# Two-layer conditioned trunk of attention, state-space scan, pooling and gated feed-forward

A Trainium2 kernel in Tile, and a series of changes to it. Each change is traced through the code, then its result is given.

For each of two layers the kernel normalises and modulates `x`, computes attention, a chunked state-space scan and a pooling branch, and adds their projection back to `x`; a gated feed-forward part follows. Matrix products run on the tensor engine, those of the projections with operands split into a high and a low part, while the vector, scalar and GPSIMD engines do the casts, sums and activations. The feed-forward up-projection runs as 22 units over halved operands: seven block products per unit accumulate in PSUM, with weights drawn through the tag ring `RING`, and `finish` stores each gated result to `act_d`. The down-projection then reloads these in groups through `acts` and adds them to `x`. Slots of the tagged pools, tracked data dependencies and a few explicit edges order the work.

## The inputs

The reference program's inputs, by name, type and shape:

~~~text
x: float32 [1, 1024, 1024]
c: float32 [1, 1024]
positions: int32 [1, 1024]
ada_w: float32 [2, 1024, 6144]
ada_b: float32 [2, 6144]
norm1_g: float32 [2, 1024]
w_in: float32 [2, 1024, 2568]
ssd_conv_w: float32 [2, 4, 1024]
ssd_conv_b: float32 [2, 1024]
ssd_dt_bias: float32 [2, 8]
ssd_a_log: float32 [2, 8]
ssd_d: float32 [2, 8]
ssd_norm_g: float32 [2, 512]
pool_w: float32 [2, 4, 64, 64]
pool_scale: float32 [2, 256]
w_out: float32 [2, 1024, 1024]
norm2_g: float32 [2, 1024]
ffn_up: float32 [2, 1024, 5632]
ffn_conv_w: float32 [2, 3, 5632]
ffn_conv_b: float32 [2, 5632]
ffn_down: float32 [2, 2816, 1024]
final_g: float32 [1024]
~~~

## The kernel

This version passes the check below. Parts that the changes do not touch are left out, as marked.

~~~python
import math
from contextlib import ExitStack
import concourse.bass as bass
import concourse.tile as tile
from concourse import mybir
from concourse._compat import with_exitstack
F32 = mybir.dt.float32
F32R = mybir.dt.float32r
I32 = mybir.dt.int32
AF = mybir.ActivationFunctionType
ALU = mybir.AluOpType
PSUM = bass.MemoryType.PSUM
T = 1024
D = 1024
L = 2
EPS = 1e-6
NFF = 22
GROUPS = (4, 4, 4, 4, 2, 4)
ORDER = ("a1 A1 B0 a1 A1 C0 a3 A1 a2 A2 X0 A2 a3 A1 a1 X1 A1 a2 b1 z0 b2 s1 A1 B1 A1 b1 s1 b2 s1 A1 s1 b2 z1 "
         "s1 A1 b1 s3 b4 C1 A2 s1 A1 X3 A1 X2 A3 u0 m1 t1 A2 m1 t1 A1 t1 u1 A1 z2 p0 p1 o t1 z3 t2 x q1 t2 y "
         "q3 n1 v0 q3 n1 q1 v1")
START = "x0 x1 c0 h0 w0 S0 S1 C0 R0 R1 H0 X0 M0 c1 h1 w1 C1 H1 N1"
WP4 = 8 * 132
RING = ("ex",) * 6 + ("pm", "pt") * 2 + ("xd", "bc", "th") * 2
CUTS = ((0, 512, 1024), (0, 512, 1024), (0, 512, 768, 1024))
_COLS = [("n1g", 8), ("n2g", 8), ("adab", 48), ("cw", 32), ("cb", 8), ("sng", 4), ("psc", 2),
         ("dsk", 4), ("dtb", 8), ("alog", 8)]
_OFF = {}
# ... lines 29 to 32 left out
NPAR = _n
CH_B = (4, 8)
CH_C = (5, 9)
CH_XS = (6, 7, 10, 11)
CH_Z = (12, 13, 14, 15)
CH_U = (16, 17)
@with_exitstack
def tile_trunk(ctx, tc, xT_d, c_d, ck_d, adas_d, pos_d, par_d, pff_d, fg_d, adaw_d, win_d, wv_d, poolw_d, wout_d, up_d, down2_d, down_d,
# ... lines 41 to 45 left out
    const = ctx.enter_context(tc.tile_pool(name="const", bufs=1))
    hp = ctx.enter_context(tc.tile_pool(name="hp", bufs=16))
    iop = ctx.enter_context(tc.tile_pool(name="iop", bufs=16))
    p4p = ctx.enter_context(tc.tile_pool(name="p4p", bufs=3))
    p2p = ctx.enter_context(tc.tile_pool(name="p2p", bufs=3))
    rawp = ctx.enter_context(tc.tile_pool(name="rawp", bufs=2))
    whp = ctx.enter_context(tc.tile_pool(name="whp", bufs=4))
    wlp = ctx.enter_context(tc.tile_pool(name="wlp", bufs=4))
    smp = ctx.enter_context(tc.tile_pool(name="smp", bufs=2))
    psA = ctx.enter_context(tc.tile_pool(name="psA", bufs=2, space=PSUM))
    psB = ctx.enter_context(tc.tile_pool(name="psB", bufs=4, space=PSUM))
    drp = ctx.enter_context(tc.tile_pool(name="drp", bufs=1, space=bass.MemoryType.DRAM))
    nosync = mybir.DependencyInfo(mybir.DependencyClass.NoSync, mybir.DependencyReason.DATA)
    def after(ins, dep, info=nosync):
        if dep is not None:
            tc.add_manual_dep(ins.ins, dep.ins.name, info, reason="order of the phases")
        return ins
    def ht(name):
        return hp.tile([128, T], F32R, tag="h", name=name)
    def io(name, dt=F32):
        return iop.tile([128, T], dt, tag="io", name=name)
    def p4(name, dt=F32, n=T):
        return p4p.tile([128, WP4], dt, tag="p4", name=name)[:, 0:n]
    def p2(name, tag, bufs):
        return p2p.tile([128, 512], F32, tag=tag, name=name, bufs=bufs)
    def pa(name):
        return psA.tile([128, T], F32, tag="pa", name=name)
    def pb(name, tag):
        return psB.tile([128, 512], F32, tag=tag, name=name, bufs=2 if tag == "ps" else 1)
    def sm(name, n, tag=None, bufs=None):
        return smp.tile([128, n], F32, tag=tag or name, name=name, bufs=bufs or 1)
    HALF = (slice(0, 512), slice(512, 1024))
    PARTS = [[slice(a, b) for a, b in zip(p, p[1:])] for p in CUTS]
    ident = const.tile([128, 128], F32, name="ident")
    tri = const.tile([128, 128], F32, name="tri")
    ones = const.tile([128, 128], F32, name="ones")
    neg = const.tile([128, 512], F32, name="neg")
    crow = const.tile([128, 40], F32, name="crow")
    fg = const.tile([128, 8], F32, name="fg")
    eps = const.tile([128, 1], F32, name="eps")
    cact = const.tile([128, D], F32, name="cact")
    ccol = const.tile([128, 8], F32, name="ccol")
    par = [const.tile([128, NPAR], F32, name=f"par{l}") for l in range(L)]
    mod = [const.tile([128, 48], F32, name=f"mod{l}") for l in range(L)]
    mod2 = const.tile([128, 8], F32, name="mod2")
    acol = [const.tile([128, 16], F32, name=f"acol{l}") for l in range(L)]
# ... lines 92 to 97 left out
    def P(l, key, i=0, n=1):
        o = _OFF[key] + i
        return par[l][:, o:o + n]
# ... lines 101 to 103 left out
    def ada_col(l, j, take=None):
        for i in range(2):
            r = take("araw") if take else rawp.tile([128, 528], F32, tag="raw", name="araw")[:, 0:512]
            nc.sync.dma_start(r, adaw_d[l, j, :, HALF[i]])
            dve.scalar_tensor_tensor(r, r, 1.0, cact[:, HALF[i]], ALU.mult, ALU.mult,
                                     accum_out=mod[l][:, j:j + 1] if i == 0 else mod2[:, j % 8:j % 8 + 1])
        if j % 8 == 7:
            s = slice(j - 7, j + 1)
            dve.tensor_tensor(mod[l][:, s], mod[l][:, s], mod2, op=ALU.add)
            ada_fin(l, j // 8, 0, 8)
    def ada_fin(l, part, k, n):
        s = slice(part * 8 + k, part * 8 + k + n)
        dve.tensor_tensor(mod[l][:, s], mod[l][:, s], P(l, "adab", part * 8 + k, n), op=ALU.add)
        if part in (1, 4):
            w = (0 if part == 1 else 8) + k
            dve.scalar_tensor_tensor(acol[l][:, w:w + n], mod[l][:, s], 1.0,
                                     P(l, "n1g" if part == 1 else "n2g", k, n), ALU.add, ALU.mult)
    def wcast(raw, n):
        hi = whp.tile([128, 528], F32R, tag="wh", name="whi")
        lo = wlp.tile([128, 528], F32R, tag="wl", name="wlo")
        act.copy(hi[:, 0:n], raw)
        dve.tensor_tensor(lo[:, 0:n], raw, hi[:, 0:n].bitcast(F32), op=ALU.subtract)
        return hi, lo
    def wload(src, n):
        return [wcast(wraw(src[:, i * n:(i + 1) * n], n), n) for i in range(2)]
    def vweights(l):
        return wload(wv_d[l, 0], 528) + wload(wv_d[l, 1], 528)
    def table(dep):
        return after(nc.scalar.preload_act_table_set("natural_log_exp_and_others"), dep)
    def rstd_from(ss_ps, n, out, tmp, tab):
        after(act.activation(out, ss_ps, AF.Ln, bias=eps, scale=1.0 / n), tab)
        act.activation(out, out, AF.Exp, scale=-0.5)
        dve.scalar_tensor_tensor(tmp, out, -0.5 / n, out, ALU.mult, ALU.mult)
        dve.scalar_tensor_tensor(tmp, ss_ps, n * EPS, tmp, ALU.add, ALU.mult)
        dve.scalar_tensor_tensor(out, tmp, 1.5, out, ALU.add, ALU.mult)
    def square_add(acc, t, first, eng=dve):
        if first:
            return act.activation(acc, t, AF.Square)
        sq = p2("sq", "nh", 3)[:, 0:acc.shape[-1]]
        r = act.activation(sq, t, AF.Square)
        eng.tensor_tensor(acc, acc, sq, op=ALU.add)
        return r
    def rstd(acc, n, tab):
        w = acc.shape[-1]
        ps = pb("ssps", "pt")[:, 0:w]
        mm(ps, ones, acc, start=True, stop=True)
        rs = p2("rs", "nr", 2)[:, 0:w]
        rstd_from(ps, n, rs, acc, tab)
        return rs
    def rstd_begin(acc, n, tag, tab):
        nb = acc.shape[-1] // 128
        ps = pa("ssps")[:, 0:512] if tag == "pa" else pb("ssps", tag)
        for b in range(nb):
            mm(ps[:, b:b + 1], acc[:, b * 128:(b + 1) * 128], ones[:, 0:1], start=True, stop=True)
        r, t = sm("rcol", 4, bufs=2), sm("rtmp", 4, bufs=2)
        rstd_from(ps[:, 0:nb], n, r[:, 0:nb], t[:, 0:nb], tab)
        return ps, r, nb
    def rstd_spread(ps, r, nb):
        for b in range(nb):
            spread_last[0] = mm(ps[:, b * 128:(b + 1) * 128], r[:, b:b + 1].to_broadcast([128, 128]), ident, start=True, stop=True)
        return ps[:, 0:nb * 128]
    spread_last = [None]
    def modulate(l, which, k, hs, rs, hi, lo):
        t = p2("ht", "nh", 3)[:, 0:rs.shape[-1]]
        dve.scalar_tensor_tensor(t, x[k][:, hs], acol[l][:, which * 8 + k:which * 8 + k + 1], rs, ALU.mult, ALU.mult)
        j = (24 if which else 0) + k
        shc = mod[l][:, j:j + 1]
        act.activation(hi[k][:, hs], t, AF.Identity, bias=shc)
        dve.scalar_tensor_tensor(lo[k][:, hs], t, shc, hi[k][:, hs].bitcast(F32), ALU.add, ALU.subtract)
    def htiles(name):
        t = [(ht(f"{name}h"), ht(f"{name}l")) for _ in range(8)]
        return [a for a, _ in t], [b for _, b in t]
    def gemm(ps, w, hi, lo, s, kk):
        n = len(w)
        for i in range(n):
            (wh, wl), k = w[i], kk[i]
            mm(ps, wh, hi[k][:, s], start=i == 0, stop=False)
            mm(ps, wh, lo[k][:, s], start=False, stop=False)
            mm(ps, wl, hi[k][:, s], start=False, stop=i == n - 1)
    def cols(hi, lo, n):
        return [(hi[:, k * 128:(k + 1) * 128], lo[:, k * 128:(k + 1) * 128]) for k in range(n)]
    def chunk_w(src):
        return [w for hi, lo in wload(src, 512) for w in cols(hi, lo, 4)]
    def proj_half(w, ps, hi, lo, hf):
        gemm(ps[:, HALF[hf]], w, hi, lo, HALF[hf], range(8))
    def proj(src, hi, lo, name, begun=None):
        if begun:
            w, ps = begun
        else:
            w, ps = chunk_w(src), pa(name)
            proj_half(w, ps, hi, lo, 0)
        proj_half(w, ps, hi, lo, 1)
        return ps
    def wspare(raw, p4s):
        if p4s:
            t = p4("wkeep", F32R)
            hi, lo = t[:, 0:512], t[:, 512:1024]
        else:
            hi, lo = [p2p.tile([128, 512], F32R, tag="th", name="wkeep", bufs=2)[:] for _ in range(2)]
        act.copy(hi, raw)
        dve.tensor_tensor(lo, raw, hi.bitcast(F32), op=ALU.subtract)
        return cols(hi, lo, 4)
    def wraw(src, n):
        raw = rawp.tile([128, 528], F32, tag="raw", name="wraw")
        nc.sync.dma_start(raw[:, 0:n], src)
        return raw[:, 0:n]
# ... lines 210 to 284 left out
    posi = smp.tile([128, 64], I32, tag="dtsp", name="posi", bufs=1)
    nc.scalar.dma_start(posi, pos_d)
    trig_d = drp.tile([2, 8, 2, T], F32, name="trig_d")
    rope_d = drp.tile([128, T], F32, name="rope_d")
# ... lines 289 to 292 left out
    x_d = drp.tile([8, 128, T], F32, name="x_d")
    def rope_table(dep):
# ... lines 295 to 300 left out
        MAGIC = 1.5 * 2.0 ** 23
# ... lines 302 to 309 left out
        PI_ = 3.1415925
# ... lines 311 to 319 left out
    def mixer_start(l, hi, lo, wv):
        vs = [io(f"V{i}")[:].rearrange("p (b n) -> p b n", n=256) for i in range(2)]
        return {"l": l, "h": (hi, lo), "w": wv, "V": vs, "dt": sm("dtt", 64)}
# ... lines 323 to 344 left out
    def layer(l, hi, lo, end, st):
# ... lines 346 to 350 left out
        def qkproj(ch):
            ps = proj(win_d[l, ch], hi, lo, f"qk{ch}", st.get(ch))
            q = io(f"qk{ch}")
            act.copy(q, ps)
            qk[ch] = q
        def rope(j):
            R = p4("R")
            at = [(qk[2 * j + i][48:80], 32 * i) for i in range(2)]
            for t, p in at:
                nc.gpsimd.dma_start(R[p:p + 32], t)
                for i in range(2):
                    nc.gpsimd.dma_start(R[64 + p + i:96 + p:2], t[1 - i::2])
            dve.tensor_tensor(R, R, rt, op=ALU.mult)
            dve.tensor_tensor(R[0:64], R[0:64], R[64:128], op=ALU.add)
            for t, p in at:
                nc.gpsimd.dma_start(t, R[p:p + 32])
# ... lines 367 to 387 left out
        VX = io("VX")
        vx = VX[:].rearrange("p (r n) -> p r n", r=4)
        v_d = drp.tile([T, 256], F32, name=f"v_d{l}")
# ... lines 391 to 395 left out
        def vdiag(j):
            VY = io("VY")
            vy = VY[:].rearrange("p (i r n) -> p i r n", i=2, r=4)
            for hh in range(2):
                pr = slice(64 * hh, 64 * hh + 64)
                nc.gpsimd.memset(vy[pr, :, :, 64 - 64 * hh:128 - 64 * hh], 0.0)
                for i in range(2):
                    src = v_d[512 * i * (1 - hh):512 * i * (1 - hh) + 256].rearrange("(q r) n -> q r n", r=4)
                    c = (2 * j + hh) * 64
                    nc.scalar.dma_start(vy[pr, i, :, 64 * hh:64 * hh + 64], src[:, :, c:c + 64])
            return vy
# ... lines 407 to 436 left out
        acs_d = drp.tile([8, 2, 512], F32, name=f"acs_d{l}")
# ... lines 438 to 463 left out
        def softmax(S, spans, stats, P):
            nm = sm("nm", 4, bufs=3)
            for c, (a, b, m, mx, ls) in enumerate(spans):
                dve.tensor_tensor_reduce(P[:, a:b], S[:, a:b], neg[:, m:m + b - a], 1.0, -3e38, ALU.add, ALU.max, mx)
            nv = nm[:, 0:len(spans)]
            dve.tensor_scalar(nv if len(stats.shape) == 2 else nv.rearrange("p (t h) -> p t h", h=2), stats, -0.125, None,
                              op0=ALU.mult)
            for c, (a, b, m, mx, ls) in enumerate(spans):
                act.activation(P[:, a:b], P[:, a:b], AF.Exp, bias=nm[:, c:c + 1], scale=0.125, accum_out=ls)
        def attention(j):
            qq, kk, ql = stack(j)
            vy = vdiag(j)
            OF, OT, OL = p4("OF", n=WP4), p4("OT", n=WP4), p4("OL", n=WP4)
# ... lines 477 to 482 left out
            for r in range(4):
                S = pb("S", "ps")
                P = p2("P", "pm", 2)
# ... lines 486 to 496 left out
                PT = p2("PT", "pt", 2)
                act.copy(PT, tp)
                O = pb("O", "po")
# ... lines 500 to 507 left out
            o_d = drp.tile([T, 132], F32, name=f"o_d{l}{j}")
# ... lines 509 to 511 left out
            for i in range(8):
                k0, n = max(i - 1, 0) * 128, min(i + 1, 2) * 128
                qs = slice(i * 128, i * 128 + 128)
                S = pb("S", "ps")
                P = p2("P", "pm", 2)
# ... lines 517 to 526 left out
                PT = p2("PT", "pt", 2)
                act.copy(PT[:, 0:2 * n], tp[:, 0:2 * n])
                O = pb("O", "po")
# ... lines 530 to 538 left out
            M = sm("M", 16).rearrange("p (b h) -> p b h", h=2)
            W = sm("W", 32).rearrange("p (i b h) -> p i b h", i=2, h=2)
            Z = sm("Z", 32).rearrange("p (i b h) -> p i b h", i=2, h=2)
# ... lines 542 to 555 left out
            for hf in range(2):
                bs = slice(4 * hf, 4 * hf + 4)
                dve.tensor_tensor(ol[:, bs, 0:128], ol[:, bs, 0:128], ot[:, bs, 0:128], op=ALU.add)
                tp = pb("oTp", "pt")
                for b in range(4):
                    nc.tensor.transpose(tp[:, b * 128:(b + 1) * 128], ol[:, 4 * hf + b, 0:128], ident)
                act.copy(oT[j][:, HALF[hf]], tp)
        def convsilu(ch, cc, name):
            ps = proj(win_d[l, ch], hi, lo, name)
            acc = io(name)
            act.activation(acc, ps, AF.Identity, bias=cwh[:, 32 + cc:33 + cc], scale=cwh[:, 24 + cc:25 + cc])
            for s in (1, 2, 3):
                w = cwh[:, (3 - s) * 8 + cc:(3 - s) * 8 + cc + 1]
                dve.scalar_tensor_tensor(acc[:, s:T], ps[:, 0:T - s], w, acc[:, s:T], ALU.mult, ALU.add)
            for hf in range(2):
                th = p2("th", "th", 2)
                act.activation(th, acc[:, HALF[hf]], AF.Tanh)
                dve.scalar_tensor_tensor(acc[:, HALF[hf]], th, 1.0, acc[:, HALF[hf]], ALU.add, ALU.mult)
            return acc
        def zsilu(j):
            ps = proj(win_d[l, CH_Z[j]], hi, lo, f"z{j}")
            z = io(f"z{j}")
            for hf in range(2):
                hs = HALF[hf]
                th = p2("th", "th", 2)
                act.activation(th, ps[:, hs], AF.Tanh, scale=0.5)
                dve.scalar_tensor_tensor(z[:, hs], th, 1.0, ps[:, hs], ALU.add, ALU.mult)
            return z
        def ssd_chunk(g, c, Bt, Ct, xs, H):
            cs = slice(c * 128, (c + 1) * 128)
            h4 = slice(g * 4, g * 4 + 4)
            pr = pb("pr", "ps")
            mm(pr[:, 0:128], Bt[:, cs], Ct[:, cs], start=True, stop=True)
            nc.tensor.transpose(pr[:, 128:256], Bt[:, cs], ident)
            for j in range(2):
                nc.tensor.transpose(pr[:, 256 + j * 128:384 + j * 128], xs[j][:, cs], ident)
            cb = smp.tile([128, 256], F32, tag="cb", name="cb", bufs=2)
            dve.tensor_tensor(cb[:, 0:128], pr[:, 0:128], tri, op=ALU.mult)
            act.copy(cb[:, 128:256], pr[:, 128:256])
            xd = smp.tile([128, 2, 4, 64], F32, tag="xd", name="xd", bufs=2)
            p4h = pr[:, 256:512].rearrange("p (h e) -> p h e", h=4)
            dve.tensor_tensor(xd[:, 0], p4h, dt3[:, c, h4].unsqueeze(2).to_broadcast([128, 4, 64]), op=ALU.mult)
            bc = smp.tile([128, 512], F32, tag="bc", name="bc", bufs=2)
            nc.gpsimd.dma_start(bc, acs_d[c, g:g + 1].to_broadcast([128, 512]))
            bc4 = bc[:].rearrange("p (j h n) -> p j h n", j=2, h=2)
            E = p2("E", "nr", 2)
            E3 = E[:, 0:256].rearrange("p (j n) -> p j n", j=2)
            Lm = p2("Lm", "nh", 3)
            L3 = Lm[:].rearrange("p (h n) -> p h n", h=4)
            for h in range(4):
                act.activation(L3[:, h], bc[:, h * 128:(h + 1) * 128], AF.Relu, scale=-1.0,
                               bias=acs[:, c * 8 + g * 4 + h:c * 8 + g * 4 + h + 1])
            if c > 0:
                for hh in range(2):
# ... lines 610 to 614 left out
            if c < 7:
                dve.tensor_tensor(xd[:, 1], xd[:, 0], ds3[:, c, h4].unsqueeze(2).to_broadcast([128, 4, 64]), op=ALU.mult)
                st = pb("st", "pt")
                mm(st[:, 0:256], cb[:, 128:256], xd[:, 1].rearrange("p h e -> p (h e)"), start=True, stop=True)
                Hn = smp.tile([128, 256], F32, tag="H", name=f"H{g}", bufs=2)
                if c == 0:
                    act.copy(Hn, st[:, 0:256])
                else:
# ... lines 623 to 625 left out
                    dve.tensor_tensor(Hn, Hn, st[:, 0:256], op=ALU.add)
            Yp = pb("Yp", "po")
            for h in range(4):
                p0 = 64 * (h % 2)
                mm(Yp[p0:p0 + 64, (h // 2) * 128:(h // 2) * 128 + 128], xd[:, 0, h, :],
                             Lm[:, h * 128:(h + 1) * 128], start=True, stop=True)
            if c > 0:
                for j in range(2):
                    mm(Yp[:, 256 + j * 128:384 + j * 128], H[:, j * 128:(j + 1) * 128], Ct[:, cs], start=True, stop=True)
            yo = Yp[:, 0:256]
            if c > 0:
# ... lines 637 to 643 left out
        def ssd_norm(g):
            Y = xs[2 * g:2 * g + 2]
            for j in range(2):
                dve.scalar_tensor_tensor(Y[j], Y[j], 0.5, z[g * 2 + j], ALU.mult, ALU.mult)
            for hf in range(2):
                hs = HALF[hf]
                acc = p2("acc", "nr", 2)[:]
                for j in range(2):
                    sq = square_add(acc, Y[j][:, hs], j == 0)
# ... lines 653 to 655 left out
                yield
        def split(src, h_, l_, halves=(0, 1)):
            for hf in halves:
                act.copy(h_[:, HALF[hf]], src[:, HALF[hf]])
                dve.tensor_tensor(l_[:, HALF[hf]], src[:, HALF[hf]], h_[:, HALF[hf]].bitcast(F32), op=ALU.subtract)
            return h_, l_
        def pool_in(cc):
            ps = proj(win_d[l, CH_U[cc]], hi, lo, f"u{cc}")
            u = io(f"u{cc}")
            act.copy(u, ps)
            return u
        def pool(cc, u):
            s = p4("ps0")
            act.copy(s[:, 0:1], u[:, 0:1])
            dve.tensor_tensor(s[:, 1:T], u[:, 1:T], u[:, 0:T - 1], op=ALU.add)
            def dbl(src, w, p0):
                o = p4("ps1")
                act.copy(o[p0:128, 0:w], src[p0:128, 0:w])
                dve.tensor_tensor(o[p0:128, w:T], src[p0:128, w:T], src[p0:128, 0:T - w], op=ALU.add)
                return o
            if cc == 0:
                res = [(s, 0), (dbl(s, 2, 64), 64)]
            else:
                s = dbl(s, 2, 0)
                s = dbl(s, 4, 0)
                res = [(s, 0), (dbl(s, 8, 64), 64)]
            for gi, (r, p0) in enumerate(res):
                w = (2, 4, 8, 16)[cc * 2 + gi]
                pp = slice(p0, p0 + 64)
# ... lines 685 to 689 left out
                dve.tensor_tensor(pd[pp, 0:16], e[pp], u[pp, 0:16], op=ALU.subtract)
            h_, l_ = ht("plh"), ht("pll")
            pw = p2("pw", "th", 2)[:, 0:128]
            nc.scalar.dma_start(pw, poolw_d[l, cc])
            for hf in range(2):
                pp_ = pb("plp", "pt")
                mm(pp_, pw, pd[:, HALF[hf]], start=True, stop=True)
                sc = P(l, "psc", cc)
                act.activation(h_[:, HALF[hf]], pp_, AF.Identity, scale=sc)
                dve.scalar_tensor_tensor(l_[:, HALF[hf]], pp_, sc, h_[:, HALF[hf]].bitcast(F32), ALU.mult, ALU.subtract)
            return h_, l_
        todo = [p * 8 + k for p in (2, 4, 3) for k in range(8)] if l == 0 else []
        oT = [None, None]
        Bt, Ct, xs, z, us = [None] * 2, [None] * 2, [None] * 4, [None] * 4, [None] * 2
        def ssd(g):
            H = None
            for c in range(8):
                H = ssd_chunk(g, c, Bt[g], Ct[g], xs[2 * g:2 * g + 2], H)
                yield
        def project(t):
            g, i = int(t[1]), t[0]
            if i == "B":
                Bt[g] = convsilu(CH_B[g], 4 + g, f"B{g}")
            elif i == "C":
                Ct[g] = convsilu(CH_C[g], 6 + g, f"C{g}")
            elif i == "X":
                xs[g] = convsilu(CH_XS[g], g, f"xs{g}")
            elif i == "z":
                z[g] = zsilu(g)
            else:
                us[g] = pool_in(g)
        def take(it, n):
            for _ in range(n):
                next(it, None)
        steps = {"a": attention(0), "b": attention(1), "s": ssd(0), "t": ssd(1), "m": ssd_norm(0), "n": ssd_norm(1)}
        pl, x = [], []
        for t in ORDER.split():
# ... lines 727 to 734 left out
            elif t == "x":
                for k in range(8):
                    x.append(io(f"xx{l}_{k}"))
                    nc.scalar.dma_start(x[k], x_src[k])
            elif t[0] == "p":
                pl.append(pool(int(t[1]), us[int(t[1])]))
            elif t == "o":
                sp = [split(o, ht("oh"), ht("ol")) for o in oT]
                steps["q"] = accum_group(wout_d[l, 0], pl + sp, 16, l)
            elif t == "y":
                yh = [io("yh", F32R) for _ in range(4)]
                yl = [io("yl", F32R) for _ in range(2)] + [ht("yl") for _ in range(2)]
                for j in range(2):
                    split(xs[j], yh[j], yl[j])
# ... lines 749 to 752 left out
    def ffn(l, ys, end):
        nonlocal x
        xf_d = drp.tile([8, 128, T], F32, name=f"xf_d{l}")
        act_d = [drp.tile([128, T], F32, name=f"act_d{l}_{f}") for f in range(NFF)]
        H0, H1 = HALF
        dsh = sm("dsh", 4)
        dve.tensor_tensor(dsh, mod[l][:, 28:32], mod[l][:, 24:28], op=ALU.subtract)
        acol2 = lambda k: acol[l][:, 8 + k:9 + k]
        sh2 = lambda k: mod[l][:, 24 + k:25 + k]
        ops = {n: [None] * 4 for n in ("B11", "B21", "B22", "T1", "T2", "T3", "T4")}
        ring = [0]
        def wr(name, dt=F32):
            ring[0] += 1
            t = RING[(ring[0] - 1) % len(RING)]
            return (smp if t in ("xd", "bc") else p2p).tile([128, 512], dt, tag=t, name=name, bufs=RING.count(t))[:]
        def both(t):
            return t[:, H0], t[:, H1]
        def store(k, hs):
            nc.scalar.dma_start(xf_d[k, :, hs], x[k][:, hs])
        def first_half(k, hs, rs):
            t = x[k][:, hs]
            dve.scalar_tensor_tensor(t, t, acol2(k), rs, ALU.mult, ALU.mult)
            n = "B11" if k < 4 else "B21"
            h_, l_ = ops[n][k % 4] = both(ht(n))
            act.activation(h_, t, AF.Identity, bias=sh2(k))
            dve.scalar_tensor_tensor(l_, t, sh2(k), h_.bitcast(F32), ALU.add, ALU.subtract)
        def hl(h_, l_, raw):
            act.copy(h_, raw)
            dve.tensor_tensor(l_, raw, h_.bitcast(F32), op=ALU.subtract)
        def others(rs):
            for k in range(8):
                t = x[k][:, H1]
                dve.scalar_tensor_tensor(t, t, acol2(k), rs, ALU.mult, ALU.mult)
                if k < 4:
                    nc.gpsimd.tensor_tensor(x[k][:, H0], t, x[k][:, H0], op=ALU.subtract)
            t2 = [r[:, h] for r in (p4("T2"), p4("T2")) for h in HALF]
            for j in range(4):
                dve.scalar_tensor_tensor(t2[j], x[j + 4][:, H1], sh2(j + 4), x[j][:, H0], ALU.add, ALU.subtract)
                h24, l24 = ht("T24h"), ht("T24l")
                ops["T2"][j], ops["T4"][j] = zip(both(h24), both(l24))
                hl(*ops["T2"][j], t2[j])
            yield "T2"
            for j in range(4):
                h13, l13 = io("T13h", F32R), io("T13l", F32R)
                ops["T1"][j], ops["T3"][j] = zip(both(h13), both(l13))
                hl(*ops["T1"][j], x[j][:, H0])
            yield "T1"
            for j in range(4):
                t12 = x[j][:, H1]
                dve.scalar_tensor_tensor(t12, x[j + 4][:, H1], dsh[:, j:j + 1], t12, ALU.add, ALU.subtract)
                hl(*ops["T3"][j], t12)
            yield "T3"
            b22 = [io("B22", F32R) for _ in range(4)]
            for j in range(4):
                t21 = x[j + 4][:, H0]
                dve.scalar_tensor_tensor(t21, t21, sh2(j + 4), t2[j], ALU.add, ALU.subtract)
                hl(*ops["T4"][j], t21)
            yield "T4"
            for j in range(4):
                t22 = x[j + 4][:, H1]
                h_, l_ = ops["B22"][j] = both(b22[j])
                b22_last[0] = act.activation(h_, t22, AF.Identity, bias=sh2(j + 4))
                dve.scalar_tensor_tensor(l_, t22, sh2(j + 4), h_.bitcast(F32), ALU.add, ALU.subtract)
            yield "B22"
        b22_last = [None]
        steps, made = [], {"B11", "B21"}
        def second_half(hs, rs):
            steps.append(others(rs))
        def ready(name):
            while name not in made:
                made.add(next(steps[0]))
        def product(ps, raw, name, first, dep=None, w=None):
            ready(name)
            wh, wl = w or wcast(raw, 512)
            for k in range(4):
                c = slice(k * 128, k * 128 + 128)
                h_, l_ = ops[name][k]
                after(mm(ps, wh[:, c], h_, start=first and k == 0, stop=False, skip_group_check=not first), dep)
                mm(ps, wh[:, c], l_, start=False, stop=False, skip_group_check=not first)
                mm(ps, wl[:, c], h_, start=False, stop=k == 3, skip_group_check=not first)
        pas = []
        def chain(f):
            if f % 2 == 0:
                pas.append(pa("px"))
            return pas[-1][:, HALF[f % 2]]
        units = {}
        class Unit:
            pass
        def up_w(name, c, i):
            t = wr(name)
            nc.sync.dma_start(t, up_d[l, c, :, HALF[i]])
            return t
        FIRST = ((0, 0), (0, 1), (1, 0), (1, 1), (2, 0), (3, 0), (2, 1))
        def begin():
            for i, (f, second) in enumerate(FIRST):
                raw, w = wraw(up_d[l, f, :, HALF[second]], 512), None
                if i > 3:
                    w = wr("wkeep", F32R), wr("wkeep", F32R)
                    hl(*w, raw)
                if not second:
                    units.setdefault(f, Unit()).X = chain(f)
                    product(units[f].X, raw, "B11", True, spread_last[0] if i == 3 else None, w)
                else:
                    units[f].V1 = pb("pv", ("ps", "ps", "po")[f])
                    product(units[f].V1, raw, "B21", True, spread_last[0] if i == 3 else None, w)
        def prepare(f):
            u = units.setdefault(f, Unit())
            begun = any(g == f for g, _ in FIRST)
            op = nc.gpsimd.tensor_tensor
            u.A11, u.S3, u.A22 = up_w("A11", f, 0), up_w("A21", NFF + f, 0), up_w("A22", NFF + f, 1)
            u.S1 = wr("S1")
            u.S2 = u.A11 if begun else wr("S2")
            op(u.S1, u.S3, u.A22, op=ALU.add)
            op(u.S3, u.A11, u.S3, op=ALU.subtract)
            op(u.S2, u.S1, u.A11, op=ALU.subtract)
            u.A12 = up_w("A12", f, 1)
            u.S4 = u.A12 if (f, 1) in FIRST else wr("S4")
            op(u.S4, u.A12, u.S2, op=ALU.subtract)
        def evict(t, ps):
            with tc.high_priority():
                act.copy(t, ps)
            return t
        def add(t, ps, s, dep=None):
            with tc.high_priority():
                after(dve.tensor_tensor(t, ps, s, op=ALU.add), dep)
        def p1(f):
            u = units[f]
            if not hasattr(u, "X"):
                u.X = chain(f)
                product(u.X, u.A11, "B11", True)
            u.s1 = evict(p2("s1", "nh", 3), u.X)
        def p6(f):
            u = units[f]
            product(u.X, u.S2, "T2", False)
            u.U2 = evict(p2("U2", "nr", 2), u.X)
        def p7(f):
            u = units[f]
            product(u.X, u.S3, "T3", False)
            u.U3 = evict(p2("U3", "nh", 3), u.X)
        def p4_(f):
            u = units[f]
            product(u.X, u.A22, "T4", False)
            evict(u.U[:, H0], u.X)
        def p2_(f):
            u = units[f]
            if not hasattr(u, "V1"):
                u.V1 = pb("pv", ("ps", "po")[f % 2])
                product(u.V1, u.A12, "B21", True)
        def p5(f):
            u = units[f]
            u.V = pb("pv", ("pt", "ps", "ps", "pt")[f] if f < 4 else ("ps", "pt")[f % 2])
            product(u.V, u.S1, "T1", True)
            if f == 1:
                ready("B22")
            u.G, u.U = io("G"), io("U")
            add(u.G[:, H0], u.V1, u.s1, b22_last[0] if f == 1 else None)
        def p5_end(f):
            u = units[f]
            add(u.U[:, H1], u.V, u.U3, b22_last[0] if f == 1 else None)
        def p3(f):
            u = units[f]
            product(u.V, u.S4, "B22", False)
            add(u.G[:, H1], u.V, u.U2)
        def unit(f):
            if f == 0:
                for g in (0, 1):
                    p1(g)
                    p6(g)
                p5(0)
                p7(0)
                p5_end(0)
                return
            if f == 1:
                p7(1)
                p4_(0)
                p5(1)
                p5_end(1)
                p3(0)
                return
            if f < NFF:
                prepare(f)
                p1(f)
            p4_(f - 1)
            if f < NFF:
                p6(f)
            if f == NFF - 1:
                p2_(f)
            p3(f - 1)
            finish(f - 2)
            if f < NFF:
                p7(f)
                p2_(f)
                p5(f)
                p5_end(f)
        def conv(t, cc, name):
            acc = p4(name)
            act.activation(acc, t, AF.Identity, bias=pff[:, 132 + cc:133 + cc], scale=pff[:, 88 + cc:89 + cc])
            for s in (1, 2):
                dve.scalar_tensor_tensor(acc[:, s:T], t[:, 0:T - s], pff[:, (2 - s) * 44 + cc:(2 - s) * 44 + cc + 1],
                                         acc[:, s:T], ALU.mult, ALU.add)
            return acc
        pff = sm("pff", 176)
        nc.scalar.dma_start(pff, pff_d[l])
        prepare(0)
        prepare(1)
        accum_last(wout_d[l, 1], ys, 16, l, None, PARTS[0], first_half, begin, second_half, store)
        todo = [(0, 40 + k) for k in range(8)] + [(1, p * 8 + k) for p in (1, 0, 2, 4, 3, 5) for k in range(8)] if l == 0 else []
        def ada(n, take=None):
            for _ in range(n):
                if todo:
                    ada_col(*todo.pop(0), take)
        def acts(fs, pool):
            out = []
            for f in fs:
                h_, l_ = pool("ah"), pool("al")
                for hs in HALF:
                    raw = wr("raw")
                    nc.sync.dma_start(raw, act_d[f][:, hs])
                    act.copy(h_[:, hs], raw)
                    dve.tensor_tensor(l_[:, hs], raw, h_[:, hs].bitcast(F32), op=ALU.subtract)
                out.append((h_, l_))
            return out
        si = None
        def finish(f):
            nonlocal si
            p = units.pop(f)
            g = conv(p.G, f, "fg")
            u = conv(p.U, NFF + f, "fu")
            si = act.activation(g, g, AF.Silu)
            dve.tensor_tensor(g, g, u, op=ALU.mult)
            (nc.sync if f < NFF - 2 else nc.gpsimd).dma_start(act_d[f], g)
        for f in range(NFF + 1):
            if f == NFF:
                pre = [wraw(down_d[l, 0, n], 512) for n in (0, 1)]
                m0 = acts(range(GROUPS[0]), ht)
            unit(f)
            if 6 < f < 19:
                ada(1)
        finish(NFF - 1)
        x = []
        for k in range(8):
            x.append(io(f"xd{l}_{k}"))
            nc.sync.dma_start(x[k], xf_d[k])
        f0 = 0
        for g, n in enumerate(GROUPS):
            fs = range(f0, f0 + n)
            f0 += n
            if g == len(GROUPS) - 1:
                accum_last(down_d[l, g - 1], acts(fs, lambda m: io(m, F32R)), 40, l, si, *end)
            else:
                m = acts(fs, ht) if g else m0
                for i, _ in enumerate(accum_group(down_d[l, g] if n == 4 else down2_d[l], m, 40, l, () if g else pre)):
                    if g:
                        ada(1 + (n > 2 and i % 2), wr)
    cnt_ = [0]
    def accum(ps, n, hs, gcol, l):
        dve.scalar_tensor_tensor(x[n][:, hs], ps, mod[l][:, gcol + n:gcol + n + 1], x[n][:, hs],
                                 ALU.mult, ALU.add)
    def acc_ps():
        cnt_[0] += 1
        return pb("dn", ("ps", "ps", "po")[cnt_[0] % 3])
    def wquad(src, n, kept, m=4, raw=None):
        raw = wraw(src[n], m * 128) if raw is None else raw
        return wspare(raw, n < 7) if kept and n > 3 else cols(*wcast(raw, m * 128), m)
    def accum_group(src, m, gcol, l, raws=()):
        mh, ml = zip(*m)
        for n in range(8):
            w = wquad(src, n, False, len(m), raws[n] if n < len(raws) else None)
            ps = pa("dq")
            for hs in HALF:
                gemm(ps[:, hs], w, mh, ml, hs, range(len(m)))
            dve.scalar_tensor_tensor(x[n], ps, mod[l][:, gcol + n:gcol + n + 1], x[n], ALU.mult, ALU.add)
            yield
    def accum_last(src, m, gcol, l, dep, parts, then, early, rest=None, store=None):
        mh, ml = zip(*m)
        tab = table(dep)
        w, done = [], None
        for hs in parts:
            acc = p2("acc", "nr", 2)[:, 0:hs.stop - hs.start]
            for n in range(8):
                if not done:
                    w.append(wquad(src, n, True))
                elif early:
                    then(n, *done)
                ps = acc_ps()[:, 0:hs.stop - hs.start]
                gemm(ps, w[n], mh, ml, hs, range(4))
                accum(ps, n, hs, gcol, l)
                if store:
                    store(n, hs)
                square_add(acc, x[n][:, hs], n == 0, nc.gpsimd if rest and n < 7 else dve)
                if done and not early:
                    then(n, *done)
            done = hs, rstd_spread(*rstd_begin(acc, D, "pt", tab))
        if early:
            early()
        if rest:
            rest(*done)
        else:
            for n in range(8):
                then(n, *done)
    def final(k, hs, rs):
        t = x[k][:, hs]
        dve.scalar_tensor_tensor(t, t, fg[:, k:k + 1], rs, ALU.mult, ALU.mult)
        nc.sync.dma_start(out_d[k, :, hs], t)
    st = {}
    for l in range(L):
        if l + 1 < L:
            nxt, nst = [], {}
            def mod1(k, hs, rs):
                if not nxt:
                    nxt.extend(htiles("h1"))
                modulate(l + 1, 0, k, hs, rs, *nxt)
            def first_mixer():
                n = l + 1
                nst.update(mixer_start(n, *nxt, vweights(n)))
                vproj(nst, range(4), ("pa", "pa"))
                for ch in range(2):
                    w = [c for i in range(2) for c in wspare(wraw(win_d[n, ch, :, HALF[i]], 512), ch + i < 2)]
                    nst[ch] = (w, pa("qk0"))
                    proj_half(*nst[ch], *nxt, 0)
                for k in range(8):
                    nc.scalar.dma_start(x_d[k], x[k])
# ... lines 1075 to 1078 left out
_OUT = "out_dram"
# ... lines 1080 to 1104 left out
def layout(i):
# ... lines 1106 to 1113 left out
    o["pos"] = con(np.tile(a["positions"].reshape(16, 64), (8, 1)))
    def col(v, n):
        return v.reshape(n, 128).T
# ... lines 1117 to 1137 left out
    rot = np.concatenate([np.arange(16, 64), pair, 64 + pair, np.arange(80, 128)])
    cols = np.concatenate([s + (rot if i < 4 else np.arange(128)) for i, s in enumerate(st)])
    kn = lambda m, n: m.reshape(L, 8, 128, n, 128).transpose(0, 3, 2, 1, 4)
    o["win"] = con(kn(w[:, :, cols], 18)).reshape(L, 18, 128, 1024)
# ... lines 1142 to 1156 left out
def kernel(**inputs):
    import concourse.bacc as _bacc
    from concourse.bass_utils import run_bass_kernel_spmd as _run
    nc = _bacc.Bacc("TRN2", target_bir_lowering=False, num_devices=1, dynamic_dma_scratch_size=4096)
    arrays, args = {}, []
    for name, v in layout(inputs).items():
        arrays[f"in_{name}"] = v
        args.append(nc.dram_tensor(f"in_{name}", v.shape, mybir.dt.from_np(v.dtype), kind="ExternalInput").ap())
    args.append(nc.dram_tensor(_OUT, (8, 128, T), F32, kind="ExternalOutput").ap())
# ... lines 1166 to 1171 left out
~~~

## The check

Each version is built for the chip and then run in the instruction-level simulator with its race detector on. The run must end, and the outputs must be finite and agree with the reference within bounds. A version can fail by a data race (a PSUM bank conflict among them), a semaphore race, a deadlock, NaN or inf, wrong values, a read of memory that it has not written, or a refusal by the build. The simulator fills memory that was never written with NaN and refuses most reads of bytes that still belong to an earlier tile. Tile gives a tile its slot at its first write; tiles of one tag take their slots in the order in which the code first writes them, while other ready work may be reordered; a deadlock over slots is found when the kernel is built.

## Change 1, to the kernel above

~~~diff
--- before.py
+++ after.py
@@ -980,19 +980,18 @@
             u = conv(p.U, NFF + f, "fu")
             si = act.activation(g, g, AF.Silu)
             dve.tensor_tensor(g, g, u, op=ALU.mult)
-            (nc.sync if f < NFF - 2 else nc.gpsimd).dma_start(act_d[f], g)
+            nc.sync.dma_start(act_d[f], g)
         for f in range(NFF + 1):
             if f == NFF:
-                pre = [wraw(down_d[l, 0, n], 512) for n in (0, 1)]
                 m0 = acts(range(GROUPS[0]), ht)
             unit(f)
-            if 6 < f < 19:
+            if f > 6 and f % 2:
                 ada(1)
         finish(NFF - 1)
         x = []
         for k in range(8):
             x.append(io(f"xd{l}_{k}"))
-            nc.sync.dma_start(x[k], xf_d[k])
+            nc.scalar.dma_start(x[k], xf_d[k])
         f0 = 0
         for g, n in enumerate(GROUPS):
             fs = range(f0, f0 + n)
@@ -1001,9 +1000,8 @@
                 accum_last(down_d[l, g - 1], acts(fs, lambda m: io(m, F32R)), 40, l, si, *end)
             else:
                 m = acts(fs, ht) if g else m0
-                for i, _ in enumerate(accum_group(down_d[l, g] if n == 4 else down2_d[l], m, 40, l, () if g else pre)):
-                    if g:
-                        ada(1 + (n > 2 and i % 2), wr)
+                for i, _ in enumerate(accum_group(down_d[l, g] if n == 4 else down2_d[l], m, 40, l)):
+                    ada(1 + (n > 2 and i % 2), wr)
     cnt_ = [0]
     def accum(ps, n, hs, gcol, l):
         dve.scalar_tensor_tensor(x[n][:, hs], ps, mod[l][:, gcol + n:gcol + n + 1], x[n][:, hs],
@@ -1011,13 +1009,13 @@
     def acc_ps():
         cnt_[0] += 1
         return pb("dn", ("ps", "ps", "po")[cnt_[0] % 3])
-    def wquad(src, n, kept, m=4, raw=None):
-        raw = wraw(src[n], m * 128) if raw is None else raw
+    def wquad(src, n, kept, m=4):
+        raw = wraw(src[n], m * 128)
         return wspare(raw, n < 7) if kept and n > 3 else cols(*wcast(raw, m * 128), m)
-    def accum_group(src, m, gcol, l, raws=()):
+    def accum_group(src, m, gcol, l):
         mh, ml = zip(*m)
         for n in range(8):
-            w = wquad(src, n, False, len(m), raws[n] if n < len(raws) else None)
+            w = wquad(src, n, False, len(m))
             ps = pa("dq")
             for hs in HALF:
                 gemm(ps[:, hs], w, mh, ml, hs, range(len(m)))
~~~

The change drops the two prefetched `down_d` tiles, moves the last `act_d` stores to `nc.sync` and the `xf_d` reloads to `nc.scalar`, and respaces the `ada` calls. Two things are to be checked: whether every `mod` column taken from `todo` is complete before `accum_group` or the next layer reads it, and whether each moved transfer still waits for its producer and its slot.

`todo` holds 8 + 48 = 56 pairs for layer 0 and none for layer 1. `f > 6 and f % 2` is true for 7, 9, ..., 21, so eight calls use up `(0, 40 + k)`. The eighth has `j % 8 == 7`, which adds `mod2` and runs `ada_fin` before any `accum_group` with `gcol` 40 reads those columns. Groups 0 to 3 then take 8 + 4 = 12 pairs each, 48 in all, ahead of `accum_last` and its `*end`. Every column is complete when read.

For group 0 `wquad` loads the same `down_d` rows, and each `wcast` frees one of two `raw` slots. `act_d` and `xf_d` are `drp` tiles, so a reload waits on its store's semaphore; queue order, which the Trainium skill's page "DMA: Bandwidth & Descriptors" says does not order completion, is not relied on. The last stores wait on products whose weights `nc.sync` loaded earlier. The eight reloaded `x` tiles find `io` slots because the eight `T13h` and `T13l` tiles are last read by `p5(21)` and `p7(21)`, which no reload feeds.

Verdict: it passes the check.

Result: the version passed the check.

## Change 2, on top of change 1

~~~diff
--- before.py
+++ after.py
@@ -763,8 +763,8 @@
         ring = [0]
         def wr(name, dt=F32):
             ring[0] += 1
-            t = RING[(ring[0] - 1) % len(RING)]
-            return (smp if t in ("xd", "bc") else p2p).tile([128, 512], dt, tag=t, name=name, bufs=RING.count(t))[:]
+            t = ("pm", "pt", "th", "xd", "bc")[ring[0] % 5]
+            return (smp if t in ("xd", "bc") else p2p).tile([128, 512], dt, tag=t, name=name, bufs=2)[:]
         def both(t):
             return t[:, H0], t[:, H1]
         def store(k, hs):
@@ -802,7 +802,6 @@
                 dve.scalar_tensor_tensor(t12, x[j + 4][:, H1], dsh[:, j:j + 1], t12, ALU.add, ALU.subtract)
                 hl(*ops["T3"][j], t12)
             yield "T3"
-            b22 = [io("B22", F32R) for _ in range(4)]
             for j in range(4):
                 t21 = x[j + 4][:, H0]
                 dve.scalar_tensor_tensor(t21, t21, sh2(j + 4), t2[j], ALU.add, ALU.subtract)
@@ -810,19 +809,16 @@
             yield "T4"
             for j in range(4):
                 t22 = x[j + 4][:, H1]
-                h_, l_ = ops["B22"][j] = both(b22[j])
-                b22_last[0] = act.activation(h_, t22, AF.Identity, bias=sh2(j + 4))
+                h_, l_ = ops["B22"][j] = both(io("B22", F32R))
+                act.activation(h_, t22, AF.Identity, bias=sh2(j + 4))
                 dve.scalar_tensor_tensor(l_, t22, sh2(j + 4), h_.bitcast(F32), ALU.add, ALU.subtract)
             yield "B22"
-        b22_last = [None]
         steps, made = [], {"B11", "B21"}
         def second_half(hs, rs):
             steps.append(others(rs))
-        def ready(name):
+        def product(ps, raw, name, first, dep=None, w=None):
             while name not in made:
                 made.add(next(steps[0]))
-        def product(ps, raw, name, first, dep=None, w=None):
-            ready(name)
             wh, wl = w or wcast(raw, 512)
             for k in range(4):
                 c = slice(k * 128, k * 128 + 128)
@@ -872,78 +868,51 @@
             with tc.high_priority():
                 act.copy(t, ps)
             return t
-        def add(t, ps, s, dep=None):
+        def add(t, ps, s):
             with tc.high_priority():
-                after(dve.tensor_tensor(t, ps, s, op=ALU.add), dep)
-        def p1(f):
-            u = units[f]
-            if not hasattr(u, "X"):
-                u.X = chain(f)
-                product(u.X, u.A11, "B11", True)
-            u.s1 = evict(p2("s1", "nh", 3), u.X)
-        def p6(f):
-            u = units[f]
-            product(u.X, u.S2, "T2", False)
-            u.U2 = evict(p2("U2", "nr", 2), u.X)
-        def p7(f):
-            u = units[f]
+                dve.tensor_tensor(t, ps, s, op=ALU.add)
+        def unit(f):
+            if f:
+                p = units[f - 1]
+            if f < NFF:
+                if f > 1:
+                    prepare(f)
+                u = units[f]
+                begun = hasattr(u, "X")
+                if not begun:
+                    u.X = chain(f)
+                    product(u.X, u.A11, "B11", True)
+                s1 = evict(p2("s1", "nh", 3), u.X)
+            if f:
+                product(p.X, p.A22, "T4", False)
+                evict(p.U[:, H0], p.X)
+            if f < NFF:
+                product(u.X, u.S2, "T2", False)
+                u.U2 = evict(p2("U2", "nr", 2), u.X)
+            last = f == NFF - 1
+            if last:
+                u.V1 = pb("pv", ("ps", "po")[f % 2])
+                product(u.V1, u.A12, "B21", True)
+            if f:
+                product(p.V, p.S4, "B22", False)
+                add(p.G[:, H1], p.V, p.U2)
+            if f > 1:
+                finish(f - 2)
+            if f == NFF:
+                return
+            u.V = pb("pv", ("pt", "ps", "ps", "pt")[f] if f < 4 else ("ps", "pt")[f % 2])
+            if f == 0:
+                product(u.V, u.S1, "T1", True)
             product(u.X, u.S3, "T3", False)
-            u.U3 = evict(p2("U3", "nh", 3), u.X)
-        def p4_(f):
-            u = units[f]
-            product(u.X, u.A22, "T4", False)
-            evict(u.U[:, H0], u.X)
-        def p2_(f):
-            u = units[f]
+            U3 = evict(p2("U3", "nh", 3), u.X)
             if not hasattr(u, "V1"):
                 u.V1 = pb("pv", ("ps", "po")[f % 2])
                 product(u.V1, u.A12, "B21", True)
-        def p5(f):
-            u = units[f]
-            u.V = pb("pv", ("pt", "ps", "ps", "pt")[f] if f < 4 else ("ps", "pt")[f % 2])
-            product(u.V, u.S1, "T1", True)
-            if f == 1:
-                ready("B22")
             u.G, u.U = io("G"), io("U")
-            add(u.G[:, H0], u.V1, u.s1, b22_last[0] if f == 1 else None)
-        def p5_end(f):
-            u = units[f]
-            add(u.U[:, H1], u.V, u.U3, b22_last[0] if f == 1 else None)
-        def p3(f):
-            u = units[f]
-            product(u.V, u.S4, "B22", False)
-            add(u.G[:, H1], u.V, u.U2)
-        def unit(f):
-            if f == 0:
-                for g in (0, 1):
-                    p1(g)
-                    p6(g)
-                p5(0)
-                p7(0)
-                p5_end(0)
-                return
-            if f == 1:
-                p7(1)
-                p4_(0)
-                p5(1)
-                p5_end(1)
-                p3(0)
-                return
-            if f < NFF:
-                prepare(f)
-                p1(f)
-            p4_(f - 1)
-            if f < NFF:
-                p6(f)
-            if f == NFF - 1:
-                p2_(f)
-            p3(f - 1)
-            finish(f - 2)
-            if f < NFF:
-                p7(f)
-                p2_(f)
-                p5(f)
-                p5_end(f)
+            add(u.G[:, H0], u.V1, s1)
+            if f:
+                product(u.V, u.S1, "T1", True)
+            add(u.U[:, H1], u.V, U3)
         def conv(t, cc, name):
             acc = p4(name)
             act.activation(acc, t, AF.Identity, bias=pff[:, 132 + cc:133 + cc], scale=pff[:, 88 + cc:89 + cc])
~~~

The change replaces `RING` in `wr` with five tags of two buffers and folds the per-product helpers into one `unit` function, without the `b22_last` dependencies. Two things are to be checked: whether the `B22` tiles obtain `io` slots alongside `x`, `G` and `U`, and whether the `th` slots taken in `prepare(0)` and `prepare(1)` can be released before `wspare` needs them in `accum_last`.

After the `T1` stage the 16 `io` slots are eight `x` tiles and eight `T13h` and `T13l`. The `T3` stage is the last reader of `x[0]` to `x[3]`; those four slots serve `G` and `U` of unit 0 and two `B22` tiles. Steps 0 and 1 of the `B22` loop free `x[4]` and `x[5]` for the other two, and `x[6]` and `x[7]` serve unit 1. The `io` count closes.

`ring[0]` is raised before use, so `prepare(0)` draws `pt`, `th`, `xd`, `bc`, `pm`, and `prepare(1)` draws the same. The two `A21` tiles are loaded first and hold both `th` slots. At `n` 7 `wspare` needs `th` for `wkeep`.

An `A21` becomes `S3`, last read by the `T3` cast. Unit 0's `T3` cast is the eleventh tile on `wh`, which has four slots: `accum_last` has four ahead, `begin` four, `T2` and `T1` one each. At least one of `begin`'s must be released, by a product over `B11` or `B21`. Both need the first half's `rstd_begin`, which needs the `gemm` of `n` 7, which needs `wkeep`. The circle is closed.

Verdict: it deadlocks.

Result: the version deadlocked.

~~~text
DeadlockException: Deadlock detected!
Tile pff_13347 (needed by I-13348, InstDMACopy from kernel.py::924) is waiting for a slot of tag 'pff' (without tag= or offset=, a tile's tag is its name) of pool 'smp' (bufs=1); all of that tag's slots are held by pff_3913.
Tile wkeep_4108 (needed by I-4110, InstTensorCopy from kernel.py::203) is waiting for a slot of tag 'th' of pool 'p2p' (bufs=2); all of that tag's slots are held by A21_3917, A21_3930.
Tile wraw_4412 (needed by I-4413, InstDMACopy from kernel.py::208) is waiting for a slot of tag 'raw' of pool 'rawp' (bufs=2); all of that tag's slots are held by wraw_4106, wraw_4393.
Tile whi_4396 (needed by I-4398, InstTensorCopy from kernel.py::124) is waiting for a slot of tag 'wh' of pool 'whp' (bufs=4); all of that tag's slots are held by whi_3991, whi_4340, whi_4359, whi_4377.
[cut]
~~~

## Change 3, to the kernel above

~~~diff
--- before.py
+++ after.py
@@ -763,8 +763,8 @@
         ring = [0]
         def wr(name, dt=F32):
             ring[0] += 1
-            t = RING[(ring[0] - 1) % len(RING)]
-            return (smp if t in ("xd", "bc") else p2p).tile([128, 512], dt, tag=t, name=name, bufs=RING.count(t))[:]
+            t = ("pm", "pt", "th", "xd", "bc")[ring[0] % 5]
+            return (smp if t in ("xd", "bc") else p2p).tile([128, 512], dt, tag=t, name=name, bufs=2)[:]
         def both(t):
             return t[:, H0], t[:, H1]
         def store(k, hs):
~~~

The change makes `wr` cycle through five tags with two buffers each instead of following `RING`. Two things are to be checked: whether the two `th` tiles that `wspare` writes inside `accum_last` can get slots after `prepare(0)` and `prepare(1)` have drawn theirs, and whether the `wkeep` tiles of `begin` wait only on releases that do not depend on them.

`wr` raises `ring[0]` before indexing, and units 0 and 1 draw five tiles each: `pt` for `A11`, `th` for `A21`, `xd` for `A22`, `bc` for `S1`, `pm` for `A12`. Both `A21` loads stand ahead of `accum_last`, so they hold both `th` slots. In `accum_last`, `wquad` at `n` 7 reaches `wspare` with `p4s` false, and its `wkeep` tiles also carry `th`.

An `A21` turns into `S3` in place and is released by the cast in `p7`. For unit 0 that cast is the twelfth tile on `wh`, which has four slots: four come from `accum_last`, four from `begin`, then `p6(0)`, `p6(1)`, `p5(0)`. Eight must be released first, and `begin`'s four wait for `B11` and `B21`. `first_half` makes those from the first half's `rstd_spread`, whose sum includes `n` 7. That `gemm` waits for `wkeep`, so neither side moves.

`begin` draws `pt`, `th`, `xd`, `bc`, `pm`, `pt`. Its `th` tile is first written after the `wspare` pair, so it stands behind the pair that never gets a slot.

Verdict: it deadlocks.

Result: the version deadlocked.

~~~text
DeadlockException: Deadlock detected!
Tile pff_13347 (needed by I-13348, InstDMACopy from kernel.py::955) is waiting for a slot of tag 'pff' (without tag= or offset=, a tile's tag is its name) of pool 'smp' (bufs=1); all of that tag's slots are held by pff_3913.
Tile wkeep_4108 (needed by I-4110, InstTensorCopy from kernel.py::203) is waiting for a slot of tag 'th' of pool 'p2p' (bufs=2); all of that tag's slots are held by A21_3917, A21_3930.
Tile wraw_4412 (needed by I-4413, InstDMACopy from kernel.py::208) is waiting for a slot of tag 'raw' of pool 'rawp' (bufs=2); all of that tag's slots are held by wraw_4106, wraw_4393.
Tile whi_4396 (needed by I-4398, InstTensorCopy from kernel.py::124) is waiting for a slot of tag 'wh' of pool 'whp' (bufs=4); all of that tag's slots are held by whi_3991, whi_4340, whi_4359, whi_4377.
[cut]
~~~

## Change 4, on top of change 1

~~~diff
--- before.py
+++ after.py
@@ -802,7 +802,6 @@
                 dve.scalar_tensor_tensor(t12, x[j + 4][:, H1], dsh[:, j:j + 1], t12, ALU.add, ALU.subtract)
                 hl(*ops["T3"][j], t12)
             yield "T3"
-            b22 = [io("B22", F32R) for _ in range(4)]
             for j in range(4):
                 t21 = x[j + 4][:, H0]
                 dve.scalar_tensor_tensor(t21, t21, sh2(j + 4), t2[j], ALU.add, ALU.subtract)
@@ -810,19 +809,16 @@
             yield "T4"
             for j in range(4):
                 t22 = x[j + 4][:, H1]
-                h_, l_ = ops["B22"][j] = both(b22[j])
-                b22_last[0] = act.activation(h_, t22, AF.Identity, bias=sh2(j + 4))
+                h_, l_ = ops["B22"][j] = both(io("B22", F32R))
+                act.activation(h_, t22, AF.Identity, bias=sh2(j + 4))
                 dve.scalar_tensor_tensor(l_, t22, sh2(j + 4), h_.bitcast(F32), ALU.add, ALU.subtract)
             yield "B22"
-        b22_last = [None]
         steps, made = [], {"B11", "B21"}
         def second_half(hs, rs):
             steps.append(others(rs))
-        def ready(name):
+        def product(ps, raw, name, first, dep=None, w=None):
             while name not in made:
                 made.add(next(steps[0]))
-        def product(ps, raw, name, first, dep=None, w=None):
-            ready(name)
             wh, wl = w or wcast(raw, 512)
             for k in range(4):
                 c = slice(k * 128, k * 128 + 128)
@@ -872,78 +868,49 @@
             with tc.high_priority():
                 act.copy(t, ps)
             return t
-        def add(t, ps, s, dep=None):
+        def add(t, ps, s):
             with tc.high_priority():
-                after(dve.tensor_tensor(t, ps, s, op=ALU.add), dep)
-        def p1(f):
-            u = units[f]
-            if not hasattr(u, "X"):
-                u.X = chain(f)
-                product(u.X, u.A11, "B11", True)
-            u.s1 = evict(p2("s1", "nh", 3), u.X)
-        def p6(f):
-            u = units[f]
-            product(u.X, u.S2, "T2", False)
-            u.U2 = evict(p2("U2", "nr", 2), u.X)
-        def p7(f):
-            u = units[f]
+                dve.tensor_tensor(t, ps, s, op=ALU.add)
+        def unit(f):
+            if f:
+                p = units[f - 1]
+            if f < NFF:
+                if f > 1:
+                    prepare(f)
+                u = units[f]
+                begun = hasattr(u, "X")
+                if not begun:
+                    u.X = chain(f)
+                    product(u.X, u.A11, "B11", True)
+                s1 = evict(p2("s1", "nh", 3), u.X)
+            if f:
+                product(p.X, p.A22, "T4", False)
+                evict(p.U[:, H0], p.X)
+            if f < NFF:
+                product(u.X, u.S2, "T2", False)
+                u.U2 = evict(p2("U2", "nr", 2), u.X)
+            last = f == NFF - 1
+            if last:
+                u.V1 = pb("pv", ("ps", "po")[f % 2])
+                product(u.V1, u.A12, "B21", True)
+            if f:
+                product(p.V, p.S4, "B22", False)
+                add(p.G[:, H1], p.V, p.U2)
+            if f == NFF:
+                return
+            u.V = pb("pv", ("pt", "ps", "ps", "pt")[f] if f < 4 else ("ps", "pt")[f % 2])
+            if f == 0:
+                product(u.V, u.S1, "T1", True)
             product(u.X, u.S3, "T3", False)
-            u.U3 = evict(p2("U3", "nh", 3), u.X)
-        def p4_(f):
-            u = units[f]
-            product(u.X, u.A22, "T4", False)
-            evict(u.U[:, H0], u.X)
-        def p2_(f):
-            u = units[f]
+            U3 = evict(p2("U3", "nh", 3), u.X)
             if not hasattr(u, "V1"):
                 u.V1 = pb("pv", ("ps", "po")[f % 2])
                 product(u.V1, u.A12, "B21", True)
-        def p5(f):
-            u = units[f]
-            u.V = pb("pv", ("pt", "ps", "ps", "pt")[f] if f < 4 else ("ps", "pt")[f % 2])
-            product(u.V, u.S1, "T1", True)
-            if f == 1:
-                ready("B22")
             u.G, u.U = io("G"), io("U")
-            add(u.G[:, H0], u.V1, u.s1, b22_last[0] if f == 1 else None)
-        def p5_end(f):
-            u = units[f]
-            add(u.U[:, H1], u.V, u.U3, b22_last[0] if f == 1 else None)
-        def p3(f):
-            u = units[f]
-            product(u.V, u.S4, "B22", False)
-            add(u.G[:, H1], u.V, u.U2)
-        def unit(f):
-            if f == 0:
-                for g in (0, 1):
-                    p1(g)
-                    p6(g)
-                p5(0)
-                p7(0)
-                p5_end(0)
-                return
-            if f == 1:
-                p7(1)
-                p4_(0)
-                p5(1)
-                p5_end(1)
-                p3(0)
-                return
-            if f < NFF:
-                prepare(f)
-                p1(f)
-            p4_(f - 1)
-            if f < NFF:
-                p6(f)
-            if f == NFF - 1:
-                p2_(f)
-            p3(f - 1)
-            finish(f - 2)
-            if f < NFF:
-                p7(f)
-                p2_(f)
-                p5(f)
-                p5_end(f)
+            add(u.G[:, H0], u.V1, s1)
+            if f:
+                product(u.V, u.S1, "T1", True)
+            add(u.U[:, H1], u.V, U3)
         def conv(t, cc, name):
             acc = p4(name)
             act.activation(acc, t, AF.Identity, bias=pff[:, 132 + cc:133 + cc], scale=pff[:, 88 + cc:89 + cc])
~~~

The change folds the per-product helpers into one `unit` function with a new product order, allocates each `B22` tile where it is written, and drops the `b22_last` dependencies. Two things are to be checked: whether `B22`, `G` and `U` are first written in an order for which `io` slots come free, and whether every `act_d[f]` is written by `finish` before `acts` loads it.

The `T1` stage fills `io`: eight `x` tiles and eight `T13h` and `T13l` make 16. `G` and `U` of unit 0 are now created after the `T3` product, whose stage last reads `x[0]` to `x[3]`, so four slots come free. Unit 0 takes two and the first two `B22` tiles take the others. Steps 0 and 1 of the `B22` loop release `x[4]` and `x[5]` for the last two. Unit 1 reaches the `B22` product before it creates `G` and `U`, which get `x[6]` and `x[7]`. The `io` order holds.

`finish` contains the only store to `act_d[f]`. In the version it starts from, `unit` calls `finish(f - 2)`, covering `f` 0 to 20, and `finish(NFF - 1)` covers 21. The new `unit` has no such call, so 21 of 22 `act_d` tiles are never written.

At `f == NFF`, `acts(range(GROUPS[0]), ht)` first loads `act_d[0]`, half `HALF[0]`: 128 × 512 = 65536 elements, all NaN in the simulator. Nothing in the kernel gives those bytes a value before the down-projection uses them.

Verdict: it produces NaN or inf.

Result: the version produced NaN or inf.

~~~text
NonfiniteError: act_d0_0_3889 has 65536 nan elements, 100%
~~~

## Change 5, on top of change 1

~~~diff
--- before.py
+++ after.py
@@ -811,18 +811,15 @@
             for j in range(4):
                 t22 = x[j + 4][:, H1]
                 h_, l_ = ops["B22"][j] = both(b22[j])
-                b22_last[0] = act.activation(h_, t22, AF.Identity, bias=sh2(j + 4))
+                act.activation(h_, t22, AF.Identity, bias=sh2(j + 4))
                 dve.scalar_tensor_tensor(l_, t22, sh2(j + 4), h_.bitcast(F32), ALU.add, ALU.subtract)
             yield "B22"
-        b22_last = [None]
         steps, made = [], {"B11", "B21"}
         def second_half(hs, rs):
             steps.append(others(rs))
-        def ready(name):
+        def product(ps, raw, name, first, dep=None, w=None):
             while name not in made:
                 made.add(next(steps[0]))
-        def product(ps, raw, name, first, dep=None, w=None):
-            ready(name)
             wh, wl = w or wcast(raw, 512)
             for k in range(4):
                 c = slice(k * 128, k * 128 + 128)
@@ -902,13 +899,11 @@
             u = units[f]
             u.V = pb("pv", ("pt", "ps", "ps", "pt")[f] if f < 4 else ("ps", "pt")[f % 2])
             product(u.V, u.S1, "T1", True)
-            if f == 1:
-                ready("B22")
             u.G, u.U = io("G"), io("U")
-            add(u.G[:, H0], u.V1, u.s1, b22_last[0] if f == 1 else None)
+            add(u.G[:, H0], u.V1, u.s1)
         def p5_end(f):
             u = units[f]
-            add(u.U[:, H1], u.V, u.U3, b22_last[0] if f == 1 else None)
+            add(u.U[:, H1], u.V, u.U3)
         def p3(f):
             u = units[f]
             product(u.V, u.S4, "B22", False)
~~~

The change removes `ready`, so that the `B22` stage is emitted by the first product that uses it, and removes the `b22_last` dependencies from the adds. Two things are to be checked: whether the `B22` tiles can still get `io` slots at their first writes, given where `G` and `U` of unit 1 are written, and whether every operand stage is emitted before the product reading it.

`unit(1)` calls `p7(1)`, `p4_(0)`, `p5(1)`, `p5_end(1)` and `p3(0)` in that order. The first product naming `B22` is in `p3(0)`, so `G` and `U` of unit 1 are now first written before any `B22` tile. The list `b22` only names tiles; it takes no slots.

After the `T1` stage `io` holds eight `x` tiles and eight `T13h` and `T13l`. The `T3` stage frees `x[0]` to `x[3]`, and `G` and `U` of units 0 and 1 take all four. The pool is full with 8 + 4 + 4 = 16 when the first `B22` activation needs a slot. `x[4]` to `x[7]` are last read by the `B22` loop itself. The `T13` tiles serve every unit through 21. `G` of each unit waits for its `B22` product. Each `U` is read by `finish`, where `fu` follows `fg` on tag `p4`, and `fg` reads the finished `G`. All sixteen releases wait for `B22`.

The stages themselves are emitted in time: `product` advances the generator through `T2`, `T1`, `T3`, `T4`, `B22` before it reads `ops[name]`.

Verdict: it deadlocks.

Result: the version deadlocked.

~~~text
DeadlockException: Deadlock detected!
Tile pff_13347 (needed by I-13348, InstDMACopy from kernel.py::950) is waiting for a slot of tag 'pff' (without tag= or offset=, a tile's tag is its name) of pool 'smp' (bufs=1); all of that tag's slots are held by pff_3913.
Tile B22_4627 (needed by I-4681, InstActivation from kernel.py::814) is waiting for a slot of tag 'io' of pool 'iop' (bufs=16); all of that tag's slots are held by G_4575, G_4677, T13h_4543, T13h_4547, T13h_4551, T13h_4555, T13l_4544, T13l_4548, T13l_4552, T13l_4556, U_4576, U_4678, xx0_4_3494, xx0_5_3496, xx0_6_3498, xx0_7_3500.
Tile A12_5122 (needed by I-5123, InstDMACopy from kernel.py::840) is waiting for a slot of tag 'pt' of pool 'p2p' (bufs=2); all of that tag's slots are held by A12_4833, A22_4827.
[cut]
~~~
